# One transformer block: mixed attention followed by a top-4 mixture of experts

A Trainium2 kernel in raw Bass, and a series of changes to it. Each change is traced through the code, then its result is given.

The first half normalises the rows of `x`, projects them, runs sliding-window and differential attention unit by unit, and mixes the gated outputs. The second half normalises again, routes each row to four of 32 experts, builds work items of at most 384 rows, and gathers, transforms and scatter-adds the rows of each item. Five engine programs run side by side: sync and GpSimd issue the DMAs, the Tensor engine writes the PSUM banks, and the Scalar and Vector engines empty them. Shared buffers and banks are ordered by counting semaphores such as `h_ready`, `b2_done`, `acc_ready` and `slots_done`, each waited on with a value that only rises. Between routing and the item loop, 16 products of `gT` with `b2n` pass through banks 6 and 7 and are added to half-rows of `x2`.

## The inputs

The reference program's inputs, by name, type and shape:

~~~text
x: float32 [1, 1024, 1024]
attn_norm_g: float32 [1, 1024]
w_in: float32 [1, 1024, 4352]
b_in: float32 [1, 4352]
swa_sinks: float32 [1, 8]
diff_lambda_q1: float32 [1, 64]
diff_lambda_k1: float32 [1, 64]
diff_lambda_q2: float32 [1, 64]
diff_lambda_k2: float32 [1, 64]
diff_subln_g: float32 [1, 128]
w_swa_out: float32 [1, 512, 1024]
w_diff_out: float32 [1, 512, 1024]
w_o: float32 [1, 1024, 1024]
ffn_norm_g: float32 [1, 1024]
router_w: float32 [1, 1024, 32]
router_b: float32 [1, 32]
w1: float32 [1, 32, 1024, 2048]
b1: float32 [1, 32, 2048]
w2: float32 [1, 32, 1024, 1024]
b2: float32 [1, 32, 1024]
final_norm_g: float32 [1024]
~~~

## The kernel

This version passes the check below. Parts that the changes do not touch are left out, as marked.

~~~python
import numpy as np
from contextlib import ExitStack
import concourse.bass as bass
from concourse import mybir
F32 = mybir.dt.float32
BF16 = mybir.dt.bfloat16
I32 = mybir.dt.int32
U32 = mybir.dt.uint32
ALU = mybir.AluOpType
ACT = mybir.ActivationFunctionType
AX = mybir.AxisListType
P = 128
D = 1024
S = 1024
NT = S // P
KD = D // P
HD = 64
SWA_HEADS, SWA_KV = 8, 2
DIFF_HEADS = 4
NEXP, TOPK = 32, 4
FF = 1024
EPS = 1e-5
ATT_SCALE = HD ** -0.5
LAM_INIT = 0.8 - 0.6
NEG = -1.0e30
C_QA, C_KA, C_VA, C_QB, C_KB, C_VB, C_GA, C_GB, C_END = 0, 512, 640, 768, 1280, 1792, 2304, 3328, 4352
NCAT = C_GA
CHUNKS = [(C_QA, 512), (C_KA, 256), (C_QB, 512), (C_KB, 512), (C_VB, 512)]
TURNED_CHUNKS = 4
UNITS = [(kind, i, j) for i in range(NT) for j in range(4) for kind in ("swa", "diff")]
NU = len(UNITS)
# ... lines 32 to 43 left out
def units_before(kind, u):
    return sum(1 for x in UNITS[:u] if x[0] == kind)
def keys_of(unit):
    kind, i, _ = unit
    if kind == "diff":
        return list(range(i + 1))
    return [i - 1, i] if i else [0]
def program(nc, a, debug=None):
    with ExitStack() as kept:
        tabs_s = kept.enter_context(nc.sbuf_tensor("tabs_s", [P, 3 * P], F32))
        reg_h = kept.enter_context(nc.sbuf_tensor("reg_h", [P, 8192], F32))
        reg_r = kept.enter_context(nc.sbuf_tensor("reg_r", [P, 3 * 8192], F32))
        x_back = kept.enter_context(nc.semaphore("x_back"))
        attention_half(nc, a, tabs_s, reg_h, reg_r, x_back)
        expert_half(nc, a, tabs_s, reg_h, reg_r, x_back)
def attention_half(nc, a, tabs_s, reg_h, reg_r, x_back):
    tabs, rope = shape_constants()
# ... lines 61 to 63 left out
    with ctx:
        def sb(name, shape, dt=F32):
            return ctx.enter_context(nc.sbuf_tensor(name, shape, dt))
        def sem(name):
            return ctx.enter_context(nc.semaphore(name))
        pair = [ctx.enter_context(nc.psum_tensor(f"pair{i}", [P, 1024], F32)) for i in range(2)]
        bank = [pair[i // 2][:, 512 * (i % 2):512 * (i % 2 + 1)] for i in range(4)]
        bank += [ctx.enter_context(nc.psum_tensor(f"bank{i}", [P, 512], F32))[:, :] for i in range(4, 8)]
# ... lines 72 to 114 left out
        probs = [[reg_p[:, (2 * b + c) * 1024:(2 * b + c + 1) * 1024] for c in range(2)] for b in range(2)]
        pT = [reg_p[:, 4096 + b * 1024:4096 + (b + 1) * 1024] for b in range(2)]
        junk_o = reg_p[:, 6144:6144 + P]
        w_sd = reg_p.rearrange("p (a j n) -> p a j n", a=2, j=4)
        ring = [reg_ka[:, 0:1024], reg_ka[:, 1024:2048], reg_g[:, 0:1024], reg_g[:, 1024:2048]]
        sg = [[early[:, (2 * b + c) * 512:(2 * b + c + 1) * 512] for c in range(2)] for b in range(2)]
        early_in, late_in = sem("early_in"), sem("late_in")
        x_in = [sem("x_in0"), sem("x_in1")]
        rms_ready = sem("rms_ready")
        h_ready = sem("h_ready")
        h_turned = sem("h_turned")
        hT_act, hT_dve = sem("hT_act"), sem("hT_dve")
        w_in_s = [sem("w_in0"), sem("w_in1")]
# ... lines 128 to 135 left out
        o_turned, oaT_ready, obT_ready = sem("o_turned"), sem("oaT_ready"), sem("obT_ready")
        wsd_in, wo_in = sem("wsd_in"), sem("wo_in")
        gw_in = [sem(f"gw_in{i}") for i in range(4)]
        gate_ready, gate_sig, y_ready, mix_done = sem("gate_ready"), sem("gate_sig"), sem("y_ready"), sem("mix_done")
        x_d = a["x"][0].rearrange("(t p) n -> t p n", p=P)
        w_in_d = a["w_in"][0].rearrange("(k p) n -> p k n", p=P)
        N_EARLY, N_LATE = 4 * 16, 10 * 16
        NPROJ = len(CHUNKS) * NT
        block = ctx.enter_context(nc.Block())
        @block.sync
        def _(sp):
            sp.dma_start(tabs_s[:, :], tabs_d).then_inc(early_in, 16)
            sp.dma_start(g1_b, a["attn_norm_g"][0].partition_broadcast(P)).then_inc(early_in, 16)
            for t in range(2):
                sp.dma_start(xin[t], x_d[t]).then_inc(x_in[t], 16)
            sp.dma_start(early[:, D + NCAT:], rope_d).then_inc(early_in, 16)
            sp.dma_start(bias_b, a["b_in"][0, 0:NCAT].partition_broadcast(P)).then_inc(early_in, 16)
            def load_chunk(c):
                at, n = CHUNKS[c]
                if c >= 2:
                    sp.wait_ge(proj_done, NT * (c - 1))
                sp.dma_start(wch[c % 2][:, 0:8 * n].rearrange("p (k n) -> p k n", k=KD),
                             w_in_d[:, :, at:at + n]).then_inc(w_in_s[c % 2], 16)
            load_chunk(0)
            for t in range(2, NT):
                sp.wait_ge(h_ready, t - 1)
                sp.dma_start(xin[t % 2], x_d[t]).then_inc(x_in[t % 2], 16)
            load_chunk(1)
            for n, name in enumerate(("diff_lambda_q1", "diff_lambda_k1", "diff_lambda_q2", "diff_lambda_k2")):
                sp.dma_start(lamv[:, n * HD:(n + 1) * HD], a[name][0].partition_broadcast(P)).then_inc(late_in, 16)
            sp.dma_start(subln[:, :], a["diff_subln_g"][0].partition_broadcast(P)).then_inc(late_in, 16)
            sp.dma_start(sinks, a["swa_sinks"][0].partition_broadcast(P)).then_inc(late_in, 16)
            with nc.allow_non_contiguous_dma(reason="2048 gate biases, one for a partition"):
                for n in range(4):
                    sp.dma_start(gate_bias[:, 4 * n:4 * n + 4],
                                 a["b_in"][0, C_GA + 512 * n:C_GA + 512 * (n + 1)].rearrange("(k p) -> p k", p=P)).then_inc(late_in, 16)
            for c in range(2, len(CHUNKS)):
                load_chunk(c)
            w_ga_gb = [a["w_in"][0, :, at:at + D].rearrange("(k p) n -> p k n", p=P) for at in (C_GA, C_GB)]
            sp.wait_ge(pv_ready, NU)
            def load_gate(g):
                if g >= 4:
                    d, br = (g - 4) // 2, g % 2
                    sp.wait_ge(gate_ready, 4 * d + 3 + br)
                d, br = g // 2, g % 2
                sp.dma_start(ring[g % 4].rearrange("p (k n) -> p k n", k=KD),
                             w_ga_gb[br][:, :, d * P:(d + 1) * P]).then_inc(gw_in[g % 4], 16)
            for g in range(2):
                load_gate(g)
            w_swa = a["w_swa_out"][0].rearrange("(g j d) n -> g d j n", g=2, j=4)
            sp.wait_ge(o_taken, NU)
            for g in range(2):
                sp.dma_start(w_sd[64 * g:64 * g + 64, 0, :, :], w_swa[g]).then_inc(wsd_in, 16)
            sp.dma_start(w_sd[:, 1, :, :], a["w_diff_out"][0].rearrange("(j p) n -> p j n", p=P)).then_inc(wsd_in, 16)
            for g in range(2, 4):
                load_gate(g)
            sp.dma_start(wo_s, a["w_o"][0].rearrange("(k p) n -> p k n", p=P)).then_inc(wo_in, 16)
            for g in range(4, 2 * KD):
                load_gate(g)
            sp.wait_ge(gate_ready, 4 * KD)
            sp.dma_start(x2, a["x"][0].rearrange("(t p) n -> p t n", p=P)).then_inc(x_back, 16)
        @block.scalar
        def _(act):
            def norm_rms(t):
                act.wait_ge(x_in[t % 2], 16 * (t // 2 + 1))
                act.activation(junk, xin[t % 2], ACT.Square, accum_out=ss1[:, t:t + 1])
                act.drain()
# ... lines 203 to 229 left out
            def exps(u):
                kind, i, j = UNITS[u]
                n = len(keys_of(UNITS[u])) * P
                for c in range(2):
                    act.wait_ge(max_ready, 2 * u + c + 1)
                    if c == 0 and u >= 2:
                        act.wait_ge(p_turned, 2 * (u - 1))
                    s = 2 * (u % 2) + c
                    act.activation(probs[u % 2][c][:, 0:n], pair[c][:, 0:n], ACT.Exp, bias=nm[:, s:s + 1],
# ... lines 239 to 242 left out
            def store_p(u):
                kind = UNITS[u][0]
                n = len(keys_of(UNITS[u])) * P * (2 if kind == "swa" else 1)
                act.wait_ge(p_turned, 2 * u + 1)
                if u >= 2:
                    act.wait_ge(pv_ready, u - 1)
                w = min(n, 512)
                act.activation(pT[u % 2][:, 0:w], bank[4][:, 0:w], ACT.Copy).then_inc(pT_act, 1)
            act.wait_ge(late_in, N_LATE)
            for u in range(NU + 1):
                if u < NU:
# ... lines 254 to 270 left out
        def _(dve):
            dve.memset(eps_c, EPS).then_inc(lam_dot, 1)
            def norm(t):
                dve.wait_ge(rms_ready, t + 1)
                dve.reciprocal(rstd1[:, t:t + 1], rms1[:, t:t + 1])
                dve.drain()
                if t >= 2:
                    dve.wait_ge(h_turned, 2 * (t - 1))
                dve.scalar_tensor_tensor(out=hn[t % 2], in0=xin[t % 2], scalar=rstd1[:, t:t + 1], in1=g1_b,
                                         op0=ALU.mult, op1=ALU.mult).then_inc(h_ready, 1)
            def store_h(t):
                dve.wait_ge(h_turned, 2 * t + 2)
                dve.tensor_copy(hT[:, 4:8, t * P:(t + 1) * P],
                                bank[5 + 2 * (t % 2)][:, :].rearrange("p (k n) -> p k n", k=4)).then_inc(hT_dve, 1)
            def bias_and_rope(n):
                c, t = divmod(n, NT)
                at, w = CHUNKS[c]
                dve.wait_ge(proj_done, n + 1)
                b = bank[n % 2]
                if c == 4:
                    dve.tensor_tensor(vb[:, t, :], b[:, :], bias_b[:, at:at + w], ALU.add).then_inc(proj_taken, 1)
                    return
                w = P if c == 1 else 512
                if c == 1:
                    dve.tensor_tensor(va[:, t, :], b[:, P:2 * P], bias_b[:, at + P:at + 2 * P], ALU.add)
                x = biased[n % 2]
                dve.tensor_tensor(x[:, 0:w], b[:, 0:w], bias_b[:, at:at + w], ALU.add).then_inc(proj_taken, 1)
                dve.drain()
                heads = w // HD
                xv = x[:, 0:w].rearrange("p (h s e) -> p h s e", h=heads, s=2)
                r = rot[n % 2]
                rv = r[:, 0:w].rearrange("p (h s e) -> p h s e", h=heads, s=2)
                sv = sin_s[:, t, :].rearrange("p (s e) -> p s e", s=2)
                for h in range(2):
                    dve.tensor_tensor(rv[:, :, h, :], xv[:, :, 1 - h, :],
                                      sv[:, h, :].unsqueeze(1).to_broadcast([P, heads, HD // 2]), ALU.mult)
                dve.drain()
                dve.tensor_tensor(x[:, 0:w].rearrange("p (h e) -> p h e", h=heads), x[:, 0:w].rearrange("p (h e) -> p h e", h=heads),
                                  cos_s[:, t, :].unsqueeze(1).to_broadcast([P, heads, HD]), ALU.mult)
                dve.drain()
                if n >= 2:
                    dve.wait_ge(rope_turned, n - 1)
                o = roped[n % 2]
                if c == 0:
                    dve.tensor_tensor(o.rearrange("p (j g e) -> p g j e", j=4, g=2), x.rearrange("p (g j e) -> p g j e", g=2, j=4),
                                      r.rearrange("p (g j e) -> p g j e", g=2, j=4), ALU.add).then_inc(rope_ready, 1)
                else:
                    dve.tensor_tensor(o[:, 0:w], x[:, 0:w], r[:, 0:w], ALU.add).then_inc(rope_ready, 1)
            dve.wait_ge(early_in, N_EARLY)
            for t in range(NT + 1):
                if t < NT:
                    norm(t)
                if t >= 1:
                    store_h(t - 1)
                if t >= 2:
                    bias_and_rope(t - 2)
            for n in range(NT - 1, NPROJ):
                bias_and_rope(n)
            dve.wait_ge(late_in, N_LATE)
            for n in range(2):
                dve.tensor_tensor_reduce(junk_o[:, n * HD:(n + 1) * HD], lamv[:, 2 * n * HD:(2 * n + 1) * HD],
# ... lines 332 to 339 left out
            def maxima(u):
                kind, i, j = UNITS[u]
                keys = keys_of(UNITS[u])
                for c in range(2):
# ... lines 344 to 352 left out
                    if kind == "swa":
                        head = j + 4 * c
                        dve.tensor_scalar(nm[:, s:s + 1], mx[:, s:s + 1], -ATT_SCALE, neg_sinks[:, head:head + 1],
                                          ALU.mult, ALU.min).then_inc(max_ready, 1)
                    elif n > masked:
                        dve.tensor_scalar(nm[:, s:s + 1], mx[:, s:s + 1], coef[:, c:c + 1], -ATT_SCALE, ALU.max, ALU.mult).then_inc(max_ready, 1)
                    else:
                        dve.tensor_scalar(nm[:, s:s + 1], mx[:, s:s + 1], -ATT_SCALE, None, ALU.mult).then_inc(max_ready, 1)
            def exp_count(u):
                return 2 * u + 2 * units_before("swa", u)
# ... lines 363 to 381 left out
            def store_p(u):
                kind, i, j = UNITS[u]
                n = len(keys_of(UNITS[u])) * P
                if kind == "swa" or n <= 512:
                    return
                dve.wait_ge(p_turned, 2 * u + 2)
                if u >= 2:
                    dve.wait_ge(pv_ready, u - 1)
# ... lines 390 to 434 left out
                    g = sg[m % 2][br]
                    ins = dve.tensor_tensor(g, g, bank[2 + br + 2 * (m % 2)], ALU.mult)
                dve.drain()
                dve.tensor_tensor(mixT[:, d, half * 512:(half + 1) * 512], sg[m % 2][0], sg[m % 2][1], ALU.add).then_inc(mix_done, 1)
        @block.tensor
        def _(pe):
            pe.wait_ge(early_in, N_EARLY)
            def turn_h(t):
                pe.wait_ge(h_ready, t + 1)
                for half in range(2):
                    if t >= 2:
                        pe.wait_ge(hT_act if half == 0 else hT_dve, t - 1)
                    for k in range(4):
                        ins = pe.transpose(bank[4 + 2 * (t % 2) + half][:, k * P:(k + 1) * P],
                                           hn[t % 2][:, (4 * half + k) * P:(4 * half + k + 1) * P], ident)
                    ins.then_inc(h_turned, 1)
# ... lines 451 to 484 left out
            def scores(u):
# ... lines 486 to 488 left out
                for c in range(2):
                    if u >= 1:
                        sinks_too = UNITS[u - 1][0] == "swa"
                        pe.wait_ge(exp_ready, 2 * (u - 1) + 2 * units_before("swa", u - 1) + (1 if c == 0 else 3 if sinks_too else 2))
                    q = (qaT if kind == "swa" else qbT)[64 * c:64 * c + 64, j, i * P:(i + 1) * P]
                    kk = (kaT[64 * c:64 * c + 64, :] if kind == "swa" else kbT[64 * c:64 * c + 64, j, :])
# ... lines 495 to 498 left out
            def turn_p(u):
# ... lines 500 to 502 left out
                if u >= 1:
                    pe.wait_ge(pT_act, u)
                    done = sum(1 for x in UNITS[:u] if x[0] == "diff" and len(keys_of(x)) > 4)
                    if done:
                        pe.wait_ge(pT_dve, done)
                tiles = [(c, m) for c in range(2) for m in range(n)] if kind == "swa" else [(0, m) for m in range(n)]
                for at, (c, m) in enumerate(tiles):
                    ins = pe.transpose(bank[4 + at // 4][:, (at % 4) * P:(at % 4 + 1) * P],
                                       probs[u % 2][c][:, m * P:(m + 1) * P], ident)
                    if at == min(3, len(tiles) - 1):
                        ins.then_inc(p_turned, 1)
                        ins = None
                if ins is None:
                    pe.drain()
                    pe.sem_inc(p_turned, 1)
                else:
                    ins.then_inc(p_turned, 1)
            def product(u):
                kind, i, j = UNITS[u]
                keys = keys_of(UNITS[u])
                pe.wait_ge(pT_act, u + 1)
                done = sum(1 for x in UNITS[:u + 1] if x[0] == "diff" and len(keys_of(x)) > 4)
                if done:
                    pe.wait_ge(pT_dve, done)
# ... lines 527 to 588 left out
CAP = 384
CT = CAP // P
VARIANTS = [96] + list(range(128, CAP + 1, 16))
EXTRA = NEXP + (S * TOPK) // (CAP + 1)
NLIST = 48
CANDS = 2 * NEXP
ROWS = S + CAP
PIECES = 4
PC = FF // PIECES
SWIGLU_LIMIT, SWIGLU_ALPHA = 7.0, 1.702
# ... lines 599 to 617 left out
def expert_half(nc, a, tabs_s, reg_h, reg_r, x_back):
# ... lines 619 to 622 left out
    xn_d = nc.dram_tensor("xn_rows", [ROWS, D], F32, kind="Internal").ap()
    acc_d = nc.dram_tensor("acc_rows", [ROWS, D], F32, kind="Internal").ap()
    with ExitStack() as ctx:
        def sb(name, shape, dt=F32):
            return ctx.enter_context(nc.sbuf_tensor(name, shape, dt))
        def sem(name):
            return ctx.enter_context(nc.semaphore(name))
        bank = [ctx.enter_context(nc.psum_tensor(f"xbank{i}", [P, 512], F32)) for i in range(8)]
# ... lines 631 to 732 left out
        def by_tiles(eng, count, body):
            with eng.If(count <= P):
                body(1)
            with eng.Else():
                with eng.If(count <= 2 * P):
                    body(2)
                with eng.Else():
                    body(3)
        def item(eng, what, i):
            return eng.value_load(listi[0:1, what, bass.ds(i, 1)], min_val=0, max_val=(NEXP - 1, CAP)[what])
        def items(eng):
            eng.wait_ge(list_ready, 1)
            return eng.value_load(nitem[0:1, 0:1], min_val=NEXP, max_val=EXTRA)
# ... lines 746 to 750 left out
        def _(sp):
            sp.dma_start(fcs[:, :], fc_d).then_inc(route_in, 16)
            sp.dma_start(g2_b, a["ffn_norm_g"][0].partition_broadcast(P)).then_inc(route_in, 16)
            sp.dma_start(rw, a["router_w"][0].rearrange("(k p) e -> p k e", p=P)).then_inc(route_in, 16)
            sp.dma_start(rb_b, a["router_b"][0].partition_broadcast(P)).then_inc(route_in, 16)
            sp.dma_start(b1n, a["b1"][0]).then_inc(route_in, 16)
            sp.dma_start(b2n, a["b2"][0]).then_inc(route_in, 16)
            sp.wait_ge(setup, 2)
            for m in range(CT):
                sp.dma_start(xn_d[S + m * P:S + (m + 1) * P, :], zero).then_inc(zero_out, 16)
                sp.dma_start(acc_d[S + m * P:S + (m + 1) * P, :], zero).then_inc(zero_out, 16)
            def first_piece(q):
                for half in range(2):
                    sp.dma_start(w1r[:, q, :, half, :], w1_d[0, q, :, :, half, :]).then_inc(w1_in[q], 16)
            for q in range(PIECES // 2):
                first_piece(q)
            for t in range(NT):
                sp.wait_ge(xn_ready, t + 1)
                sp.dma_start(xn_d[t * P:(t + 1) * P, :], xn[t % 2]).then_inc(xn_out[t % 2], 16)
            sp.wait_ge(o_proj, 2 * NT)
            for q in range(PIECES // 2, PIECES):
                first_piece(q)
            for q in range(PIECES):
                sp.dma_start(w2r[:, q, :, :], w2_d[0, q]).then_inc(w2_in[q], 16)
            for t in range(NT):
                sp.wait_ge(acc_ready, 2 * (t + 1))
                sp.dma_start(acc_d[t * P:(t + 1) * P, :], x2[:, t, :]).then_inc(acc_out, 16)
            n_items = items(sp)
            with sp.Fori(0, EXTRA - 1) as i:
                with sp.If(i + 1 < n_items):
                    e = item(sp, 0, i + 1)
                    for q in range(PIECES):
                        sp.wait_ge(up_done, i * KD + (q + 1) * (KD // PIECES))
                        for half in range(2):
                            sp.dma_start(w1r[:, q, :, half, :],
                                         w1_d[bass.ds(e, 1), q, :, :, half, :].rearrange("o p k c -> (o p) k c")).then_inc(w1_in[q], 16)
                    for q in range(PIECES):
                        sp.wait_ge(down_done, i * KD + (q + 1) * (KD // PIECES))
                        sp.dma_start(w2r[:, q, :, :], w2_d[bass.ds(e, 1), q].rearrange("o p k c -> (o p) k c")).then_inc(w2_in[q], 16)
            sp.wait_ge(rows_added, n_items * (16 * CT) + 16)
            sp.dma_start(fin_g, a["final_norm_g"].partition_broadcast(P)).then_inc(f_g, 16)
            for t in range(NT):
                sp.dma_start(fin[t], acc_d[t * P:(t + 1) * P, :]).then_inc(f_in[t], 16)
            for t in range(NT):
                sp.wait_ge(f_ready, t + 1)
                sp.dma_start(fin_d[t], fin[t]).then_inc(f_out, 16)
            sp.wait_ge(f_out, 16 * NT)
        @block.gpsimd
        def _(pool):
            pool.dma_start(bcs[:, :], bc_d).then_inc(order_in, 16)
            def take_waits(before):
                pool.wait_ge(waits_taken, before)
                pool.tensor_tensor(spare[:, 8:9], fcs[0:1, 0:1], fcs[0:1, 1:2], ALU.add).then_inc(waits_taken, 1)
            pool.memset(spare[:, 8:9], 0.0).then_inc(waits_taken, 1)
            def gather(i_next, n):
                def rows(tiles):
                    pool.wait_ge(slots_ready, i_next + 1)
                    if not (isinstance(i_next, int) and i_next == 0):
                        pool.wait_ge(x_turned, CT * 2 * i_next)
                        take_waits(2 * i_next - 2 if isinstance(i_next, bass.RuntimeValue) else 1)
                    for m in range(tiles):
                        pool.indirect_dma_start(out=xg[:, m, :], out_offset=None, in_=xn_d,
                                                in_offset=bass.IndirectOffsetOnAxis(ap=idxg[:, m:m + 1].bitcast(U32), axis=0)).then_inc(rows_in, 16)
                    for m in range(tiles, CT):
                        pool.dma_start(spare[:, m:m + 1], fcs[0:1, m:m + 1]).then_inc(rows_in, 16)
                by_tiles(pool, n, rows)
            def scatter(i, n):
                def rows(tiles):
                    pool.wait_ge(sslots_ready, i + 1)
                    pool.wait_ge(yrow_act, CT * (i + 1) + 1)
                    pool.wait_ge(yrow_dve, CT * (i + 1) + 1)
                    take_waits(2 * i + 3)
                    for m in range(tiles):
                        pool.indirect_dma_start(out=acc_d, out_offset=bass.IndirectOffsetOnAxis(ap=idxs[:, m:m + 1].bitcast(U32), axis=0),
                                                in_=yrow[:, m, :], in_offset=None, compute_op=ALU.add).then_inc(rows_added, 16)
                    for m in range(tiles, CT):
                        pool.dma_start(spare[:, 4 + m:5 + m], fcs[0:1, m:m + 1]).then_inc(rows_added, 16)
                by_tiles(pool, n, rows)
            n_items = items(pool)
            for n in range(2):
                pool.wait_ge(xn_out[n], 16 * NT // 2)
            pool.wait_ge(zero_out, 32 * CT)
            pool.dma_start(spare[:, 9:10], fcs[0:1, 0:1]).then_inc(rows_added, 16)
            gather(0, item(pool, 1, 0))
            gather(1, item(pool, 1, 1))
            pool.wait_ge(acc_out, 16 * NT)
            with pool.Fori(0, EXTRA) as i:
                with pool.If(i < n_items):
                    n_now, n_next = item(pool, 1, i), item(pool, 1, i + 2)
                    gather(i + 2, n_next)
                    scatter(i, n_now)
        @block.scalar
        def _(act):
# ... lines 844 to 866 left out
            act.activation(gT[:, 0:512], bank[4][0:NEXP, :], ACT.Copy)
            act.activation(gT[:, 512:1024], bank[5][0:NEXP, :], ACT.Copy).then_inc(gt_taken, 1)
            def turn_x(i_next, n):
                def tiles(nt):
                    for m in range(nt):
                        act.wait_ge(x_turned, i_next * 2 * CT + (2 * m + 1))
                        act.activation(xT[:, 0:4, m * P:(m + 1) * P], bank[(6, 0, 6)[m]][:, :].rearrange("p (k n) -> p k n", k=4), ACT.Copy).then_inc(xT_act, 1 + (CT - nt) * (m == nt - 1))
                by_tiles(act, n, tiles)
# ... lines 875 to 889 left out
            def weigh_y(i, n):
                def tiles(nt):
                    act.wait_ge(sslots_ready, i + 1)
                    if nt == 1:
# ... lines 894 to 913 left out
                act.drain()
                act.activation(rms3[:, t:t + 1], ss3[:, t:t + 1], ACT.Sqrt, bias=eps_c, scale=1.0 / D).then_inc(f_rms, 1)
        @block.vector
        def _(dve):
            dve.memset(eps_c, EPS).then_inc(setup, 1)
            dve.memset(zero, 0.0).then_inc(setup, 1)
            dve.wait_ge(route_in, 6 * 16)
            dve.wait_ge(order_in, 16)
            def residual(t):
                if t == 0:
                    dve.wait_ge(x_back, 16)
                for half in range(2):
                    v = x2[:, t, half * 512:(half + 1) * 512]
                    dve.wait_ge(o_proj, 2 * t + half + 1)
                    dve.tensor_tensor(v, v, bank[2 + half][:, :], ALU.add).then_inc(x2_done, 1)
            def norm(t):
                dve.wait_ge(rms2_ready, t + 1)
                dve.reciprocal(rstd2[:, t:t + 1], rms2[:, t:t + 1])
                dve.drain()
                if t >= 2:
                    dve.wait_ge(xn_turned, 2 * (t - 1))
                    dve.wait_ge(xn_out[t % 2], 16 * (t // 2))
                dve.scalar_tensor_tensor(out=xn[t % 2], in0=x2[:, t, :], scalar=rstd2[:, t:t + 1], in1=g2_b,
                                         op0=ALU.mult, op1=ALU.mult).then_inc(xn_ready, 1)
            def store_xn(t):
# ... lines 939 to 952 left out
            def gate(t):
                dve.wait_ge(ex_ready, t + 1)
                dve.reciprocal(rexs[:, t:t + 1], exs[:, t:t + 1])
                dve.drain()
                dve.tensor_scalar(ex[:, t, :], ex[:, t, :], rexs[:, t:t + 1], None, ALU.mult)
                for k in range(TOPK):
                    dve.tensor_scalar(hot[:, k, :], iota_e, topf[:, t, k:k + 1], None, ALU.is_equal)
                dve.drain()
                dve.tensor_tensor(maskf[:, t, :], hot[:, 0, :], hot[:, 1, :], ALU.add)
                dve.tensor_scalar(gates[:, t, :], hot[:, 0, :], ex[:, t, 0:1], None, ALU.mult)
                for k in range(1, TOPK):
                    dve.drain()
                    if k >= 2:
                        dve.tensor_tensor(maskf[:, t, :], maskf[:, t, :], hot[:, k, :], ALU.add)
                    dve.scalar_tensor_tensor(out=gates[:, t, :], in0=hot[:, k, :], scalar=ex[:, t, k:k + 1], in1=gates[:, t, :],
                                             op0=ALU.mult, op1=ALU.add)
                dve.drain()
                dve.tensor_copy(maskb[:, t, 0:NEXP], maskf[:, t, :])
                dve.tensor_copy(maskb[:, t, NEXP:CANDS], maskf[:, t, :]).then_inc(mask_ready, 1)
# ... lines 972 to 976 left out
                if 3 <= t <= NT + 2:
                    best(t - 3)
                if t >= 4:
                    gate(t - 4)
                if t < NT:
                    residual(t)
            gv = gates.rearrange("p t e -> p e t")
            dve.tensor_copy(gparts[:, :, :, 0], gv)
            dve.drain()
            dve.tensor_tensor(gres, gv, gparts[:, :, :, 0], ALU.subtract)
            dve.drain()
            dve.tensor_copy(gparts[:, :, :, 1], gres)
            dve.drain()
# ... lines 990 to 1005 left out
            dve.tensor_tensor(cand_flag, cand_n, cand_first, ALU.is_gt)
            dve.tensor_scalar(cand_v[0:CANDS, 0, :], ones_f[0:CANDS, :], cand_exp, None, ALU.mult)
            dve.tensor_scalar(cand_v[0:CANDS, 2, :], ones_f[0:CANDS, :], cand_first, None, ALU.mult)
            dve.tensor_scalar(cand_n, cand_n, cand_first, float(CAP), ALU.subtract, ALU.min)
            dve.drain()
            dve.tensor_scalar(cand_v[0:CANDS, 1, :], ones_f[0:CANDS, :], cand_n, None, ALU.mult).then_inc(flag_ready, 1)
            dve.wait_ge(pos_done, 1)
            dve.tensor_copy(cand_pos, bank[0][0:CANDS, 0:1])
            dve.tensor_scalar(nitem[:, :], bank[0][:, 1:2], float(NEXP), None, ALU.add)
            dve.drain()
            dve.tensor_scalar(cand_hot[0:CANDS, :], iota_e[0:CANDS, 0:NLIST - NEXP], cand_pos, cand_flag, ALU.is_equal, ALU.mult).then_inc(cand_ready, 1)
            dve.wait_ge(list_done, 1)
            dve.tensor_copy(lists[:, :, NEXP:NLIST], bank[1][:, 0:3 * (NLIST - NEXP)].rearrange("p (v n) -> p v n", v=3))
            dve.drain()
            dve.tensor_copy(listi[:, :, :], lists[:, :, :]).then_inc(list_ready, 1)
            def slots(i_next, cond=None):
                e = item(dve, 0, i_next)
                dve.tensor_copy(rk0, rankm[:, bass.ds(e, 1), :].rearrange("p o t -> p (o t)"))
                dve.tensor_copy(basec, lists[:, 2, bass.ds(i_next, 1)])
                dve.tensor_copy(gcur[:, :, 3:6], gparts[:, bass.ds(e, 1), :, :].rearrange("p o t v -> p (o t) v"))
                dve.drain()
                dve.tensor_scalar(rk, rk0, basec, None, ALU.subtract)
                dve.drain()
                for t in range(NT):
                    ins = dve.tensor_scalar(onehot[:, t, :], iota_s, rk[:, t:t + 1], None, ALU.is_equal)
                ins.then_inc(hot_ready, 1)
            def read_slots(i_next):
                dve.wait_ge(slots_done, i_next + 1)
                v = bank[5][:, 0:CT * 6].rearrange("p (m v) -> p m v", m=CT)
                dve.tensor_scalar(padf, v[:, :, 2], -1.0, 1.0, ALU.mult, ALU.add)
                dve.tensor_scalar(idxf, v[:, :, 0], float(P), None, ALU.mult)
                dve.tensor_copy(gateg, v[:, :, 3])
                dve.drain()
                dve.tensor_tensor(padf, padf, unused_row, ALU.mult)
                dve.tensor_tensor(idxf, idxf, v[:, :, 1], ALU.add)
                dve.tensor_tensor(gateg, gateg, v[:, :, 4], ALU.add)
                dve.drain()
                dve.tensor_tensor(gateg, gateg, v[:, :, 5], ALU.add)
                dve.tensor_tensor(idxf, idxf, padf, ALU.add)
                dve.drain()
                if not (isinstance(i_next, int) and i_next == 0):
                    dve.wait_ge(rows_in, 16 * CT * i_next)
                dve.tensor_copy(idxg, idxf).then_inc(slots_ready, 1)
            def turn_x(i_next, n):
                def tiles(nt):
                    for m in range(nt):
                        dve.wait_ge(x_turned, i_next * 2 * CT + (2 * m + 2))
                        dve.tensor_copy(xT[:, 4:8, m * P:(m + 1) * P], bank[(7, 1, 7)[m]][:, :].rearrange("p (k n) -> p k n", k=4)).then_inc(xT_dve, 1 + (CT - nt) * (m == nt - 1))
                by_tiles(dve, n, tiles)
            def swiglu(i, n):
                def body(nv):
                    for f in range(KD):
                        b = 2 * (f % 2)
                        g, u, s = gl[f % 2][:, 0:nv], ul[f % 2][:, 0:nv], sg[f % 2][:, 0:nv]
                        dve.wait_ge(up_done, i * KD + (f + 1))
                        dve.tensor_scalar(g, bank[b][:, 0:nv], b1c[:, f:f + 1], SWIGLU_LIMIT, ALU.add, ALU.min).then_inc(gate_ready, 1)
                        dve.tensor_scalar(u, bank[b + 1][:, 0:nv], b1c[:, KD + f:KD + f + 1], SWIGLU_LIMIT, ALU.add, ALU.min).then_inc(up_taken, 1)
                        dve.drain()
                        dve.tensor_scalar(u, u, -SWIGLU_LIMIT, 1.0, ALU.max, ALU.add)
# ... lines 1065 to 1070 left out
            def weigh_y(i, n):
                def tiles(nt):
                    if nt == 1:
                        dve.wait_ge(down_done, (i + 1) * KD)
# ... lines 1075 to 1080 left out
            def bias(j):
                e = item(dve, 0, j)
                dve.tensor_copy(b1c, b1T[:, bass.ds(e, 1), :].rearrange("p o f -> p (o f)"))
                dve.drain()
            def pass_on():
                dve.tensor_copy(idxa, idxg)
                dve.tensor_copy(gatea, gateg)
                dve.drain()
            def keep_slots(i):
                dve.wait_ge(rows_added, 16 * CT * i + 16)
                dve.tensor_copy(idxs, idxa)
                dve.tensor_copy(gates_s, gatea).then_inc(sslots_ready, 1)
                dve.drain()
            n_items = items(dve)
            dve.sem_inc(yrow_dve, 1)
            slots(0)
            read_slots(0)
            for n in range(2 * NT):
                t, half = n // 2, n % 2
                dve.wait_ge(b2_done, n + 1)
                v = x2[:, t, half * 512:(half + 1) * 512]
                dve.tensor_tensor(v, v, bank[6 + n % 2][:, :], ALU.add).then_inc(acc_ready, 1)
            turn_x(0, item(dve, 1, 0))
            dve.wait_ge(zero_out, 32 * CT)
            dve.memset(yT[:, :, :], 0.0)
            dve.memset(actT[:, :, VARIANTS[0]:P], 0.0)
            pass_on()
            slots(1)
            read_slots(1)
            slots(2)
            dve.wait_ge(b1_taken, 1)
            bias(0)
            dve.wait_ge(acc_out, 16 * NT)
            with dve.Fori(0, EXTRA) as i:
# ... lines 1115 to 1127 left out
                dve.reciprocal(rstd3[:, t:t + 1], rms3[:, t:t + 1])
                dve.drain()
                dve.scalar_tensor_tensor(out=fin[t], in0=fin[t], scalar=rstd3[:, t:t + 1], in1=fin_g,
                                         op0=ALU.mult, op1=ALU.mult).then_inc(f_ready, 1)
        @block.tensor
        def _(pe):
            pe.wait_ge(route_in, 6 * 16)
            pe.wait_ge(order_in, 16)
            def turn_xn(t):
                pe.wait_ge(xn_ready, t + 1)
                for half in range(2):
                    if t >= 2:
                        pe.wait_ge(xnT_act if half == 0 else xnT_dve, t - 1)
                    for k in range(4):
                        ins = pe.transpose(bank[4 + 2 * (t % 2) + half][:, k * P:(k + 1) * P],
                                           xn[t % 2][:, (4 * half + k) * P:(4 * half + k + 1) * P], ident)
                    ins.then_inc(xn_turned, 1)
            def logits(t):
                pe.wait_ge(xnT_act, t + 1)
                pe.wait_ge(xnT_dve, t + 1)
                if t >= 2:
                    pe.wait_ge(logits_taken, t - 1)
                for k in range(KD):
                    ins = pe.matmul(bank[t % 2][:, 0:NEXP], xnT[t % 2][:, k, :], rw[:, k, :], start=(k == 0), stop=(k == KD - 1))
                ins.then_inc(logits_done, 1)
# ... lines 1153 to 1177 left out
            for t in range(NT):
                ins = pe.matmul(bank[2][0:CANDS, 300:301], maskb[:, t, :], one_b, start=(t == 0), stop=(t == NT - 1))
            ins.then_inc(count_done, 1)
            for t in range(NT):
                ins = pe.transpose(bank[4 + t // 4][0:NEXP, (t % 4) * P:(t % 4 + 1) * P], gates[:, t, :], ident)
            ins.then_inc(gt_done, 1)
            pe.wait_ge(flag_ready, 1)
            pe.matmul(bank[0][0:CANDS, 0:1], cand_before, cand_flag, start=True, stop=True)
            pe.matmul(bank[0][:, 1:2], ones_f[0:CANDS, :], cand_flag, start=True, stop=True).then_inc(pos_done, 1)
            pe.wait_ge(cand_ready, 1)
            w = NLIST - NEXP
            for v in range(3):
                ins = pe.matmul(bank[1][:, v * w:(v + 1) * w], cand_v[0:CANDS, v, :], cand_hot[0:CANDS, :], start=True, stop=True)
            ins.then_inc(list_done, 1)
            def slots(i_next):
                pe.wait_ge(hot_ready, i_next + 1)
                for m in range(CT):
                    for t in range(NT):
                        ins = pe.matmul(bank[5][:, m * 6:(m + 1) * 6], onehot[:, t, m * P:(m + 1) * P], gcur[:, t, :],
                                        start=(t == 0), stop=(t == NT - 1))
                ins.then_inc(slots_done, 1)
            def turn_x(i_next, n):
                pe.wait_ge(rows_in, (i_next + 1) * 16 * CT)
                def tiles(nt):
                    for m in range(nt):
                        if m == 1 and not isinstance(i_next, int):
                            pe.wait_ge(up_taken, i_next * KD - 1)
                        if m == 2:
                            pe.wait_ge(xT_act, i_next * CT + 1)
                            pe.wait_ge(xT_dve, i_next * CT + 1)
                        for k in range(KD):
                            ins = pe.transpose(bank[(6, 0, 6)[m] + k // 4][:, (k % 4) * P:(k % 4 + 1) * P], xg[:, m, k * P:(k + 1) * P], ident)
                            if k % 4 == 3:
                                ins.then_inc(x_turned, 1 + 2 * (CT - nt) * (m == nt - 1 and k == KD - 1))
                by_tiles(pe, n, tiles)
# ... lines 1213 to 1228 left out
            def down(i, n):
                def body(nv):
                    if nv <= P:
                        for q in range(PIECES):
                            pe.wait_ge(w2_in[q], (i + 1) * 16)
                            if q == 2:
                                pe.wait_ge(slots_ready, i + 3)
                            for k in range(KD):
                                if q == 0:
# ... lines 1238 to 1242 left out
                    for d in range(KD):
# ... lines 1244 to 1248 left out
                        if d == 1:
                            pe.wait_ge(slots_ready, i + 3)
                        for k in range(KD):
                            if d == 0:
# ... lines 1253 to 1256 left out
            def turn_y(i, n):
                def tiles(nt):
                    if nt == 1:
                        pe.sem_inc(y_turned, 2 * CT)
# ... lines 1261 to 1264 left out
                    for m in range(nt):
# ... lines 1266 to 1268 left out
                        for k in range(KD):
                            ins = pe.transpose(bank[(6, 4, 6)[m] + k // 4][:, (k % 4) * P:(k % 4 + 1) * P], yT[:, k, m * P:(m + 1) * P], ident)
                            if k % 4 == 3:
                                ins.then_inc(y_turned, 1 + 2 * (CT - nt) * (m == nt - 1 and k == KD - 1))
                by_tiles(pe, n, tiles)
            n_items = items(pe)
            pe.wait_ge(gt_taken, 1)
            slots(0)
            for n in range(2 * NT):
                t, half = n // 2, n % 2
                if n >= 2:
                    pe.wait_ge(acc_ready, n - 1)
                pe.matmul(bank[6 + n % 2][:, :], gT[:, t * P:(t + 1) * P], b2n[:, half * 512:(half + 1) * 512],
                          start=True, stop=True).then_inc(b2_done, 1)
            pe.wait_ge(acc_ready, 2 * NT)
            pe.wait_ge(slots_ready, 1)
            turn_x(0, item(pe, 1, 0))
            slots(1)
            reg_now, reg_next, reg_after = (pe.alloc_register(n) for n in ("tokens_now", "tokens_next", "tokens_after"))
            pe.reg_load(reg_now, listi[0:1, 1, 0:1])
            pe.reg_load(reg_next, listi[0:1, 1, 1:2])
            with pe.Fori(0, EXTRA) as i:
                with pe.If(i < n_items):
                    n_now, n_next = pe.snap(reg_now), pe.snap(reg_next)
# ... lines 1293 to 1302 left out
_INS = ["x", "attn_norm_g", "w_in", "b_in", "swa_sinks", "diff_lambda_q1", "diff_lambda_k1", "diff_lambda_q2", "diff_lambda_k2",
        "diff_subln_g", "w_swa_out", "w_diff_out", "w_o", "ffn_norm_g", "router_w", "router_b", "w1", "b1", "w2", "b2", "final_norm_g"]
def kernel(**inputs):
# ... lines 1306 to 1309 left out
    for name in _INS:
        v = np.ascontiguousarray(inputs[name])
        arrays[f"in_{name}"] = v
        args[name] = nc.dram_tensor(f"in_{name}", v.shape, mybir.dt.from_np(v.dtype), kind="ExternalInput").ap()
    args["out"] = nc.dram_tensor("out_rows", (1, S, D), F32, kind="ExternalOutput").ap()
# ... lines 1315 to 1318 left out
~~~

## The check

Each version is built for the chip and then run in the instruction-level simulator with its race detector on. The run must end, and the outputs must be finite and agree with the reference within bounds. A version can fail by a data race (a PSUM bank conflict among them), a semaphore race, a deadlock, NaN or inf, wrong values, a read of memory that it has not written, or a refusal by the build. The simulator fills memory that was never written with NaN and refuses most reads of bytes that still belong to an earlier tile.

## Change 1, to the kernel above

This one passes the check and is taken as given; a later change starts from it.

~~~diff
--- before.py
+++ after.py
@@ -927,6 +927,9 @@
                     dve.wait_ge(o_proj, 2 * t + half + 1)
                     dve.tensor_tensor(v, v, bank[2 + half][:, :], ALU.add).then_inc(x2_done, 1)
             def norm(t):
+                if t == 0:
+                    dve.wait_ge(route_in, 6 * 16)
+                    dve.wait_ge(order_in, 16)
                 dve.wait_ge(rms2_ready, t + 1)
                 dve.reciprocal(rstd2[:, t:t + 1], rms2[:, t:t + 1])
                 dve.drain()
@@ -980,6 +983,12 @@
                     gate(t - 4)
                 if t < NT:
                     residual(t)
+            def add_b2(ns):
+                for n in ns:
+                    t, half = n // 2, n % 2
+                    dve.wait_ge(b2_done, n + 1)
+                    v = x2[:, t, half * 512:(half + 1) * 512]
+                    dve.tensor_tensor(v, v, bank[6 + n % 2][:, :], ALU.add).then_inc(acc_ready, 1)
             gv = gates.rearrange("p t e -> p e t")
             dve.tensor_copy(gparts[:, :, :, 0], gv)
             dve.drain()
~~~

## Change 2, on top of change 1

~~~diff
--- before.py
+++ after.py
@@ -1018,16 +1018,18 @@
             dve.tensor_scalar(cand_n, cand_n, cand_first, float(CAP), ALU.subtract, ALU.min)
             dve.drain()
             dve.tensor_scalar(cand_v[0:CANDS, 1, :], ones_f[0:CANDS, :], cand_n, None, ALU.mult).then_inc(flag_ready, 1)
+            add_b2(range(0, 2))
             dve.wait_ge(pos_done, 1)
             dve.tensor_copy(cand_pos, bank[0][0:CANDS, 0:1])
             dve.tensor_scalar(nitem[:, :], bank[0][:, 1:2], float(NEXP), None, ALU.add)
             dve.drain()
             dve.tensor_scalar(cand_hot[0:CANDS, :], iota_e[0:CANDS, 0:NLIST - NEXP], cand_pos, cand_flag, ALU.is_equal, ALU.mult).then_inc(cand_ready, 1)
+            add_b2(range(2, 4))
             dve.wait_ge(list_done, 1)
             dve.tensor_copy(lists[:, :, NEXP:NLIST], bank[1][:, 0:3 * (NLIST - NEXP)].rearrange("p (v n) -> p v n", v=3))
             dve.drain()
             dve.tensor_copy(listi[:, :, :], lists[:, :, :]).then_inc(list_ready, 1)
-            def slots(i_next, cond=None):
+            def slots(i_next):
                 e = item(dve, 0, i_next)
                 dve.tensor_copy(rk0, rankm[:, bass.ds(e, 1), :].rearrange("p o t -> p (o t)"))
                 dve.tensor_copy(basec, lists[:, 2, bass.ds(i_next, 1)])
@@ -1103,18 +1105,16 @@
             n_items = items(dve)
             dve.sem_inc(yrow_dve, 1)
             slots(0)
+            add_b2(range(4, 6))
             read_slots(0)
-            for n in range(2 * NT):
-                t, half = n // 2, n % 2
-                dve.wait_ge(b2_done, n + 1)
-                v = x2[:, t, half * 512:(half + 1) * 512]
-                dve.tensor_tensor(v, v, bank[6 + n % 2][:, :], ALU.add).then_inc(acc_ready, 1)
+            add_b2(range(6, 10))
+            pass_on()
+            slots(1)
+            add_b2(range(10, 2 * NT))
             turn_x(0, item(dve, 1, 0))
             dve.wait_ge(zero_out, 32 * CT)
             dve.memset(yT[:, :, :], 0.0)
             dve.memset(actT[:, :, VARIANTS[0]:P], 0.0)
-            pass_on()
-            slots(1)
             read_slots(1)
             slots(2)
             dve.wait_ge(b1_taken, 1)
@@ -1140,8 +1140,6 @@
                                          op0=ALU.mult, op1=ALU.mult).then_inc(f_ready, 1)
         @block.tensor
         def _(pe):
-            pe.wait_ge(route_in, 6 * 16)
-            pe.wait_ge(order_in, 16)
             def turn_xn(t):
                 pe.wait_ge(xn_ready, t + 1)
                 for half in range(2):
@@ -1152,6 +1150,9 @@
                                            xn[t % 2][:, (4 * half + k) * P:(4 * half + k + 1) * P], ident)
                     ins.then_inc(xn_turned, 1)
             def logits(t):
+                if t == 0:
+                    pe.wait_ge(route_in, 6 * 16)
+                    pe.wait_ge(order_in, 16)
                 pe.wait_ge(xnT_act, t + 1)
                 pe.wait_ge(xnT_dve, t + 1)
                 if t >= 2:
@@ -1190,9 +1191,19 @@
             for t in range(NT):
                 ins = pe.transpose(bank[4 + t // 4][0:NEXP, (t % 4) * P:(t % 4 + 1) * P], gates[:, t, :], ident)
             ins.then_inc(gt_done, 1)
+            def b2_product(ns):
+                for n in ns:
+                    t, half = n // 2, n % 2
+                    if n >= 2:
+                        pe.wait_ge(acc_ready, n - 1)
+                    pe.matmul(bank[6 + n % 2][:, :], gT[:, t * P:(t + 1) * P], b2n[:, half * 512:(half + 1) * 512],
+                              start=True, stop=True).then_inc(b2_done, 1)
+            pe.wait_ge(gt_taken, 1)
+            b2_product(range(0, 2))
             pe.wait_ge(flag_ready, 1)
             pe.matmul(bank[0][0:CANDS, 0:1], cand_before, cand_flag, start=True, stop=True)
             pe.matmul(bank[0][:, 1:2], ones_f[0:CANDS, :], cand_flag, start=True, stop=True).then_inc(pos_done, 1)
+            b2_product(range(2, 4))
             pe.wait_ge(cand_ready, 1)
             w = NLIST - NEXP
             for v in range(3):
@@ -1281,18 +1292,13 @@
                                 ins.then_inc(y_turned, 1 + 2 * (CT - nt) * (m == nt - 1 and k == KD - 1))
                 by_tiles(pe, n, tiles)
             n_items = items(pe)
-            pe.wait_ge(gt_taken, 1)
+            b2_product(range(4, 6))
             slots(0)
-            for n in range(2 * NT):
-                t, half = n // 2, n % 2
-                if n >= 2:
-                    pe.wait_ge(acc_ready, n - 1)
-                pe.matmul(bank[6 + n % 2][:, :], gT[:, t * P:(t + 1) * P], b2n[:, half * 512:(half + 1) * 512],
-                          start=True, stop=True).then_inc(b2_done, 1)
+            b2_product(range(6, 2 * NT))
+            pe.wait_ge(slots_ready, 1)
+            slots(1)
             pe.wait_ge(acc_ready, 2 * NT)
-            pe.wait_ge(slots_ready, 1)
             turn_x(0, item(pe, 1, 0))
-            slots(1)
             reg_now, reg_next, reg_after = (pe.alloc_register(n) for n in ("tokens_now", "tokens_next", "tokens_after"))
             pe.reg_load(reg_now, listi[0:1, 1, 0:1])
             pe.reg_load(reg_next, listi[0:1, 1, 1:2])
~~~

The change spreads the `b2` products and their additions over the routing steps, moves `slots(1)` before `turn_x(0)`, and moves the Tensor engine's first waits into `logits`. Two things are to be checked: whether banks 6 and 7 have no pending reader when `b2_product(range(0, 2))` writes them, and whether the `b2_done` and `acc_ready` waits, interleaved with `pos_done`, `list_done` and `slots_done`, can all be met.

`turn_xn` writes banks 6 and 7 for odd `t`. `logits(7)` waits for `xnT_act` 8 and `xnT_dve` 8, so both copies of tile 7 have left those banks. `b2_product(range(0, 2))` stands after the transposes of `gates`, which derive from the logits, and behind `gt_taken`. Each later product `n` waits for `acc_ready` at `n - 1`, the addition that emptied its bank. With the `route_in` and `order_in` waits moved into `logits(0)`, `turn_xn` still waits for `xn_ready`, which the Vector engine raises after its own waits for both counts.

Products 0 and 1 need nothing from `add_b2`, so `add_b2(range(0, 2))` brings `acc_ready` to 2. The Tensor engine passes `flag_ready`, raises `pos_done`, and runs products 2 and 3 on counts 1 and 2. `cand_ready` precedes `add_b2(range(2, 4))`, so `list_done` follows. Products 4 and 5 use counts 3 and 4. `hot_ready` 1 precedes `add_b2(range(4, 6))`, so `slots_done` reaches 1 and `read_slots(0)` returns. The Vector engine's `slots(1)` then rewrites `onehot` after its reader has finished, and precedes `add_b2(range(10, 2 * NT))`. The last products, `hot_ready` 2 and `acc_ready` 16 are all reached before `turn_x(0)`.

Verdict: it passes the check.

Result: the version passed the check.

## Change 3, on top of change 2

~~~diff
--- before.py
+++ after.py
@@ -48,7 +48,7 @@
     if kind == "diff":
         return list(range(i + 1))
     return [i - 1, i] if i else [0]
-def program(nc, a, debug=None):
+def program(nc, a):
     with ExitStack() as kept:
         tabs_s = kept.enter_context(nc.sbuf_tensor("tabs_s", [P, 3 * P], F32))
         reg_h = kept.enter_context(nc.sbuf_tensor("reg_h", [P, 8192], F32))
@@ -118,7 +118,7 @@
         w_sd = reg_p.rearrange("p (a j n) -> p a j n", a=2, j=4)
         ring = [reg_ka[:, 0:1024], reg_ka[:, 1024:2048], reg_g[:, 0:1024], reg_g[:, 1024:2048]]
         sg = [[early[:, (2 * b + c) * 512:(2 * b + c + 1) * 512] for c in range(2)] for b in range(2)]
-        early_in, late_in = sem("early_in"), sem("late_in")
+        first_in, rope_in, late_in = sem("first_in"), sem("rope_in"), sem("late_in")
         x_in = [sem("x_in0"), sem("x_in1")]
         rms_ready = sem("rms_ready")
         h_ready = sem("h_ready")
@@ -139,17 +139,15 @@
         gate_ready, gate_sig, y_ready, mix_done = sem("gate_ready"), sem("gate_sig"), sem("y_ready"), sem("mix_done")
         x_d = a["x"][0].rearrange("(t p) n -> t p n", p=P)
         w_in_d = a["w_in"][0].rearrange("(k p) n -> p k n", p=P)
-        N_EARLY, N_LATE = 4 * 16, 10 * 16
+        N_FIRST, N_ROPE, N_LATE = 2 * 16, 2 * 16, 10 * 16
         NPROJ = len(CHUNKS) * NT
         block = ctx.enter_context(nc.Block())
         @block.sync
         def _(sp):
-            sp.dma_start(tabs_s[:, :], tabs_d).then_inc(early_in, 16)
-            sp.dma_start(g1_b, a["attn_norm_g"][0].partition_broadcast(P)).then_inc(early_in, 16)
-            for t in range(2):
-                sp.dma_start(xin[t], x_d[t]).then_inc(x_in[t], 16)
-            sp.dma_start(early[:, D + NCAT:], rope_d).then_inc(early_in, 16)
-            sp.dma_start(bias_b, a["b_in"][0, 0:NCAT].partition_broadcast(P)).then_inc(early_in, 16)
+            sp.dma_start(xin[0], x_d[0]).then_inc(x_in[0], 16)
+            sp.dma_start(g1_b, a["attn_norm_g"][0].partition_broadcast(P)).then_inc(first_in, 16)
+            sp.dma_start(tabs_s[:, :], tabs_d).then_inc(first_in, 16)
+            sp.dma_start(xin[1], x_d[1]).then_inc(x_in[1], 16)
             def load_chunk(c):
                 at, n = CHUNKS[c]
                 if c >= 2:
@@ -157,6 +155,8 @@
                 sp.dma_start(wch[c % 2][:, 0:8 * n].rearrange("p (k n) -> p k n", k=KD),
                              w_in_d[:, :, at:at + n]).then_inc(w_in_s[c % 2], 16)
             load_chunk(0)
+            sp.dma_start(early[:, D + NCAT:], rope_d).then_inc(rope_in, 16)
+            sp.dma_start(bias_b, a["b_in"][0, 0:NCAT].partition_broadcast(P)).then_inc(rope_in, 16)
             for t in range(2, NT):
                 sp.wait_ge(h_ready, t - 1)
                 sp.dma_start(xin[t % 2], x_d[t]).then_inc(x_in[t % 2], 16)
@@ -285,6 +285,8 @@
             def bias_and_rope(n):
                 c, t = divmod(n, NT)
                 at, w = CHUNKS[c]
+                if n == 0:
+                    dve.wait_ge(rope_in, N_ROPE)
                 dve.wait_ge(proj_done, n + 1)
                 b = bank[n % 2]
                 if c == 4:
@@ -316,7 +318,7 @@
                                       r.rearrange("p (g j e) -> p g j e", g=2, j=4), ALU.add).then_inc(rope_ready, 1)
                 else:
                     dve.tensor_tensor(o[:, 0:w], x[:, 0:w], r[:, 0:w], ALU.add).then_inc(rope_ready, 1)
-            dve.wait_ge(early_in, N_EARLY)
+            dve.wait_ge(first_in, N_FIRST)
             for t in range(NT + 1):
                 if t < NT:
                     norm(t)
@@ -438,7 +440,7 @@
                 dve.tensor_tensor(mixT[:, d, half * 512:(half + 1) * 512], sg[m % 2][0], sg[m % 2][1], ALU.add).then_inc(mix_done, 1)
         @block.tensor
         def _(pe):
-            pe.wait_ge(early_in, N_EARLY)
+            pe.wait_ge(first_in, N_FIRST)
             def turn_h(t):
                 pe.wait_ge(h_ready, t + 1)
                 for half in range(2):
@@ -917,8 +919,6 @@
         def _(dve):
             dve.memset(eps_c, EPS).then_inc(setup, 1)
             dve.memset(zero, 0.0).then_inc(setup, 1)
-            dve.wait_ge(route_in, 6 * 16)
-            dve.wait_ge(order_in, 16)
             def residual(t):
                 if t == 0:
                     dve.wait_ge(x_back, 16)
@@ -1191,19 +1191,9 @@
             for t in range(NT):
                 ins = pe.transpose(bank[4 + t // 4][0:NEXP, (t % 4) * P:(t % 4 + 1) * P], gates[:, t, :], ident)
             ins.then_inc(gt_done, 1)
-            def b2_product(ns):
-                for n in ns:
-                    t, half = n // 2, n % 2
-                    if n >= 2:
-                        pe.wait_ge(acc_ready, n - 1)
-                    pe.matmul(bank[6 + n % 2][:, :], gT[:, t * P:(t + 1) * P], b2n[:, half * 512:(half + 1) * 512],
-                              start=True, stop=True).then_inc(b2_done, 1)
-            pe.wait_ge(gt_taken, 1)
-            b2_product(range(0, 2))
             pe.wait_ge(flag_ready, 1)
             pe.matmul(bank[0][0:CANDS, 0:1], cand_before, cand_flag, start=True, stop=True)
             pe.matmul(bank[0][:, 1:2], ones_f[0:CANDS, :], cand_flag, start=True, stop=True).then_inc(pos_done, 1)
-            b2_product(range(2, 4))
             pe.wait_ge(cand_ready, 1)
             w = NLIST - NEXP
             for v in range(3):
@@ -1292,13 +1282,18 @@
                                 ins.then_inc(y_turned, 1 + 2 * (CT - nt) * (m == nt - 1 and k == KD - 1))
                 by_tiles(pe, n, tiles)
             n_items = items(pe)
-            b2_product(range(4, 6))
+            pe.wait_ge(gt_taken, 1)
             slots(0)
-            b2_product(range(6, 2 * NT))
+            for n in range(2 * NT):
+                t, half = n // 2, n % 2
+                if n >= 2:
+                    pe.wait_ge(acc_ready, n - 1)
+                pe.matmul(bank[6 + n % 2][:, :], gT[:, t * P:(t + 1) * P], b2n[:, half * 512:(half + 1) * 512],
+                          start=True, stop=True).then_inc(b2_done, 1)
+            pe.wait_ge(acc_ready, 2 * NT)
             pe.wait_ge(slots_ready, 1)
+            turn_x(0, item(pe, 1, 0))
             slots(1)
-            pe.wait_ge(acc_ready, 2 * NT)
-            turn_x(0, item(pe, 1, 0))
             reg_now, reg_next, reg_after = (pe.alloc_register(n) for n in ("tokens_now", "tokens_next", "tokens_after"))
             pe.reg_load(reg_now, listi[0:1, 1, 0:1])
             pe.reg_load(reg_next, listi[0:1, 1, 1:2])
~~~

The change splits `early_in` into `first_in` and `rope_in`, drops the Vector engine's early `route_in` and `order_in` waits, and returns the Tensor engine's `b2` products to one late loop. Two things are to be checked: whether every reader of the rope tables and `bias_b` is ordered after `rope_in`, and whether `b2_done` can reach each count that `add_b2` awaits, given where `cand_ready` and `list_done` stand.

The tables go to `early[:, D + NCAT:]` and the biases to `bias_b` by two DMAs that raise `rope_in` to 32 = `N_ROPE`. They are issued after `load_chunk(0)`, which has no wait. `bias_and_rope` reads `bias_b`, `sin_s` and `cos_s`, and its call with `n == 0` first waits for the 32. Later calls follow it in the same program. This place is ordered.

`b2_done` is now raised only in the loop after `n_items = items(pe)`. The Vector engine raises `flag_ready` and enters `add_b2(range(0, 2))`, where it waits for `b2_done` 1 with the count at 0. The Tensor engine passes `flag_ready`, raises `pos_done`, and waits for `cand_ready` 1 before the `cand_v` products. `cand_ready` is raised on `cand_hot`, which stands after `add_b2(range(0, 2))`. Each engine awaits an instruction behind the other's wait, and both counts stay 0.

`add_b2(range(2, 4))` ahead of `list_done` would close a second circle through `list_ready`, awaited by `items(pe)`. The Vector engine meets the first call earlier, so the kernel stops there.

Verdict: it deadlocks.

Result: the version deadlocked.

~~~text
DeadlockException: Deadlock detected!
simulate(): machine quiescent with 21 timeline(s) still parked — deadlock:
  Core 0: DVE waits for PE, PE waits for DVE.
  The program has branches, so an instruction said to be still to come may never run.
  Core 0: DVE is stuck at I-7555 (TensorTensor, kernel.py:991): b2_done (Sem169) is 0 and must be >= 1. PE I-10324 (Matmult, kernel.py:1291) would add 1, but comes 31 instructions after I-10285, where PE is stuck; 15 more instructions would add to it.
  Core 0: PE is stuck at I-10285 (Matmult, kernel.py:1200): cand_ready (Sem164) is 0 and must be >= 1. DVE I-7562 (TensorScalarPtr, kernel.py:1026) would add 1, but comes 5 instructions after I-7555, where DVE is stuck.
  Core 0: PL is stu
~~~

## Change 4, to the kernel above

~~~diff
--- before.py
+++ after.py
@@ -1181,9 +1181,19 @@
             for t in range(NT):
                 ins = pe.transpose(bank[4 + t // 4][0:NEXP, (t % 4) * P:(t % 4 + 1) * P], gates[:, t, :], ident)
             ins.then_inc(gt_done, 1)
+            def b2_product(ns):
+                for n in ns:
+                    t, half = n // 2, n % 2
+                    if n >= 2:
+                        pe.wait_ge(acc_ready, n - 1)
+                    pe.matmul(bank[6 + n % 2][:, :], gT[:, t * P:(t + 1) * P], b2n[:, half * 512:(half + 1) * 512],
+                              start=True, stop=True).then_inc(b2_done, 1)
+            pe.wait_ge(gt_taken, 1)
+            b2_product(range(0, 2))
             pe.wait_ge(flag_ready, 1)
             pe.matmul(bank[0][0:CANDS, 0:1], cand_before, cand_flag, start=True, stop=True)
             pe.matmul(bank[0][:, 1:2], ones_f[0:CANDS, :], cand_flag, start=True, stop=True).then_inc(pos_done, 1)
+            b2_product(range(2, 4))
             pe.wait_ge(cand_ready, 1)
             w = NLIST - NEXP
             for v in range(3):
@@ -1272,18 +1282,13 @@
                                 ins.then_inc(y_turned, 1 + 2 * (CT - nt) * (m == nt - 1 and k == KD - 1))
                 by_tiles(pe, n, tiles)
             n_items = items(pe)
-            pe.wait_ge(gt_taken, 1)
+            b2_product(range(4, 6))
             slots(0)
-            for n in range(2 * NT):
-                t, half = n // 2, n % 2
-                if n >= 2:
-                    pe.wait_ge(acc_ready, n - 1)
-                pe.matmul(bank[6 + n % 2][:, :], gT[:, t * P:(t + 1) * P], b2n[:, half * 512:(half + 1) * 512],
-                          start=True, stop=True).then_inc(b2_done, 1)
+            b2_product(range(6, 2 * NT))
+            pe.wait_ge(slots_ready, 1)
+            slots(1)
             pe.wait_ge(acc_ready, 2 * NT)
-            pe.wait_ge(slots_ready, 1)
             turn_x(0, item(pe, 1, 0))
-            slots(1)
             reg_now, reg_next, reg_after = (pe.alloc_register(n) for n in ("tokens_now", "tokens_next", "tokens_after"))
             pe.reg_load(reg_now, listi[0:1, 1, 0:1])
             pe.reg_load(reg_next, listi[0:1, 1, 1:2])
~~~

The change splits the Tensor engine's `b2` loop into `b2_product` calls between routing steps and puts its `slots(1)` before `turn_x(0)`, leaving the Vector engine's program as it was. Two things are to be checked: whether `acc_ready` can reach the counts awaited in `b2_product(range(2, 4))` before `list_done` is signalled, and whether `hot_ready` can reach 2 before the Tensor engine's `turn_x(0)` runs.

`acc_ready` is raised by one loop of the Vector engine, which stands after `slots(0)` and `read_slots(0)`. Those come after `dve.wait_ge(list_done, 1)` and the `listi` copy. On the Tensor side, products 0 and 1 run without an `acc_ready` wait, `pos_done` is raised, and `b2_product(range(2, 4))` begins with `n = 2`, which waits for `acc_ready` 1. The three products, the last of which raises `list_done`, come after that call. The Vector engine takes `pos_done`, raises `cand_ready`, and waits for `list_done` 1. So the Tensor engine needs an addition behind the `list_done` wait, and the Vector engine needs a signal behind the `acc_ready` wait. Both counts stay at 0.

A second circle stands further on. The Tensor engine's `slots(1)` waits for `hot_ready` 2, raised by the Vector engine's `slots(1)`. That one follows the Vector `turn_x(0)`, which waits for `x_turned` 2 from the Tensor `turn_x(0)`, now placed after the Tensor `slots(1)`. It is not met, because neither engine passes the first circle.

Verdict: it deadlocks.

Result: the version deadlocked.

~~~text
DeadlockException: Deadlock detected!
simulate(): machine quiescent with 26 timeline(s) still parked — deadlock:
  Core 0: DVE waits for PE, PE waits for DVE.
  The program has branches, so an instruction said to be still to come may never run.
  Core 0: DVE is stuck at I-7559 (TensorCopy, kernel.py:1018): list_done (Sem164) is 0 and must be >= 1. PE I-10293 (Matmult, kernel.py:1200) would add 1, but comes 4 instructions after I-10287, where PE is stuck.
  Core 0: PE is stuck at I-10287 (Matmult, kernel.py:1189): acc_ready (Sem169) is 0 and must be >= 1. DVE I-7622 (TensorTensor, kernel.py:1102) would add 1, but comes 37 instructions after I-7559, where DVE is stuck; 15 more instructions would add to it.
[cut]
~~~
